# A change to a kernel

A Trainium2 kernel in raw Bass. Each change is traced through the code before it is run; then its result is given, and at the end why.

## The inputs

From the reference program:

~~~python
D_MODEL = 1024
BATCH = 1
SEQ = 256
DEPTH = 2
GRID_W = 64
CTX_LEN = 256
HEAD_DIM = 64
A_HEADS = 8
A_KV_HEADS = 2
B_HEADS = 8
NB_KH_MAX = 8
NB_KW = 16
C_HEADS = 16
C_KV_HEADS = 2
C_WINDOW = 128
Q_BLOCK = 128
D_FF = 2816
CONV_W = 3
ROPE_THETA = 10000.0
LN_EPS = 1e-5
RMS_EPS = 1e-6
NEG = -1e30
DN_ALPHA = (2 * DEPTH) ** 0.25
DN_BETA = (8 * DEPTH) ** -0.25
N_EVEN = (DEPTH + 1) // 2
N_ODD = DEPTH // 2
A_Q = A_HEADS * HEAD_DIM
A_KV = A_KV_HEADS * HEAD_DIM
B_W = B_HEADS * HEAD_DIM
EVEN_IN = A_Q + 2 * A_KV + 3 * B_W
EVEN_MIX = A_Q + B_W
C_Q = C_HEADS * HEAD_DIM
C_KV = C_KV_HEADS * HEAD_DIM
ODD_IN = C_Q + 2 * C_KV
ODD_MIX = C_Q
EPS = 1e-6
CONV_CH = 512
CONV_WIDTH = 31
N_HEADS = 8
V_DIM = 2 * HEAD_DIM
QK_W = N_HEADS * 2 * HEAD_DIM
ATTN_W = N_HEADS * V_DIM
ROPE_BASE = 10000.0
POOL_CH = 512
POOL_WINDOWS = (2, 4, 8, 16)
POOL_GROUP = POOL_CH // len(POOL_WINDOWS)
N_BRANCH = 3
D_FF_2 = -(-(8 * D_MODEL) // (3 * 256)) * 256
N_MOD = 6
COL_A = 0
def setup_inputs(seed=0):
    out = dict(first_inputs(seed))
    for name, value in second_inputs(seed + 1).items():
        if name != "x":
            out[name + "_2"] = value
    return out
def setup_inputs(seed=0):
    import zlib
    import numpy as np
    out = dict(_drawn_inputs(seed))
    spreads = {}
    factors = {'ctx': 4.601,
     'ada_b': 5.574,
     'ev_q_gain': 8.0,
     'ev_k_gain': 8.0,
     'ev_rpb': 8.0,
     'od_sink': 8.0,
     'ffn_conv_b': 8.0,
     'g_pre_mix_2': 6.291,
     'g_post_mix_2': 6.661,
     'b_gate_2': 8.0,
     'conv_b_2': 8.0,
     'conv_ln_g_2': 8.0,
     'conv_ln_b_2': 8.0,
     'lam_q1_2': 8.0,
     'lam_k1_2': 8.0,
     'lam_q2_2': 3.695,
     'lam_k2_2': 4.314,
     'subln_g_2': 8.0,
     'g_pre_ffn_2': 5.025,
     'g_post_ffn_2': 7.005}
    for name, (base, spread) in spreads.items():
        noise = np.random.default_rng([zlib.crc32(name.encode()), seed]).standard_normal(out[name].shape)
        drawn = base * np.exp(spread * noise) if base else spread * noise
        out[name] = __import__('jax').numpy.asarray(drawn.astype(out[name].dtype))
    for name, factor in factors.items():
        out[name] = (out[name] * factor).astype(out[name].dtype)
    return out
~~~

## The kernel

This version passes the check below. Parts that the changes do not touch are left out, as marked.

~~~python
from contextlib import ExitStack
import math
import numpy as np
import concourse.bass as bass
from concourse import mybir
F32 = mybir.dt.float32
F32R = mybir.dt.float32r
ALU = mybir.AluOpType
ACT = mybir.ActivationFunctionType
AX_X = mybir.AxisListType.X
P = 128
D = 1024
KC = D // P
S = 256
TOK = 2 * S
TT = TOK // P
HD = 64
FF = 2816
FC = FF // P
GRID_W = 64
# ... lines 21 to 36 left out
    at, out = 0, {}
# ... lines 38 to 41 left out
V1, NV1 = columns([("mod_b", 48), ("ln_g", 16), ("ln_b", 16), ("conv_w", 3 * 2 * FC), ("conv_b", 2 * FC),
# ... lines 43 to 53 left out
class Linear:
    def __init__(self, name, groups, tiles, n, emptied, kind="features", halved=True, source=None, first=0, skip=0):
        self.name, self.groups, self.tiles, self.n, self.kind, self.halved = name, groups, tiles, n, kind, halved
# ... lines 57 to 62 stand in the diff
    def halved_at(self, g):
        return self.halved
def plan_linears():
# ... lines 66 to 68 left out
    for l in range(2):
# ... lines 70 to 82 left out
        plan += [Linear(f"up1_{l}", 2 * FC, [8], n, "vector")]
# ... lines 84 to 87 left out
        else:
            plan += [Linear("down1_1", 8, DOWN, n, "scalar")]
    plan += [Linear(f"{k}_0_ctx", 8, [8], S, "scalar", source=f"{k}_0", first=S) for k in ("q", "v")]
    for l in range(2):
# ... lines 92 to 105 left out
        plan += [Linear(f"up2_{l}", 2 * FC, [8], n, ("scalar", "vector"))]
# ... lines 107 to 110 left out
        else:
            plan += [Linear("down2_1", 8, DOWN, n, "scalar")]
    slab, emptied, last, half = 0, {"scalar": 0, "vector": 0}, {0: None, 1: None}, 0
    for i, L in enumerate(plan):
        L.next = plan[i + 1] if i + 1 < len(plan) else None
        L.slab0, L.half0 = slab, half
        L.empty0 = dict(emptied)
        L.before = dict(last)
# ... lines 119 to 126 left out
SPARE = 11
def plan_spare():
    order, loads = {}, {}
    uses, last = [0] * SPARE, [0] * SPARE
    for parts, places in ((("1_1_0",), [("mix1_0", g, 3) for g in (4, 5, 6)] + [("mix1_0", 7, 2), ("up1_0", 3, 5)]),
                          (("2_1_0", "2_1_1"), [("merge_0", g, 1) for g in (5, 6, 7)] +
                           [("out_0", g, 2) for g in (4, 5, 6, 7)] + [("up2_0", 3, 21)]),
                          (("2_1_2",), [("merge_1", g, 1) for g in (5, 6, 7)] +
                           [("out_1", g, 2) for g in (4, 5, 6, 7)] + [("up2_1", 3, 5)])):
        slabs = iter([(part, k) for part in parts for k in range(16)])
        slot = 8
        for name, g, count in places:
            for _ in range(count):
                one = next(slabs)
                uses[slot] += 1
                order[one] = (len(order) + 1, slot, uses[slot], last[slot])
                last[slot] = len(order)
# ... lines 144 to 146 left out
def build(nc, T):
# ... lines 148 to 150 left out
    with ctx:
        def sem(name):
            return ctx.enter_context(nc.semaphore(name))
        bank = [ctx.enter_context(nc.psum_tensor(f"bank{i}", [P, 512], F32)) for i in range(8)]
# ... lines 155 to 159 left out
        def view(name, at, words, dt=F32):
            return nc.alloc_sbuf_tensor_at(name, [P, words], dt, offset=at)
        def sb(name, words):
            return view(name, region(words), words)
        R_H, R_L = region(KC * TOK), region(KC * TOK)
        R_1, R_2, R_C = region(24 * TOK), region(24 * TOK), region(8 * TOK)
        R_W, R_WH = region(RING * SLAB * P), region(RING * SLAB * P)
        X_ = sb("x", KC * TOK)
        BIG = view("big", R_1, 24 * TOK)
        QK_ = view("qk", R_2, 16 * TOK)
        VT_ = view("v_tokens", R_2 + 4 * 16 * TOK, TT * D)
        HF = view("h_space", R_H, KC * TOK)
        LF = view("l_space", R_L, KC * TOK)
        SC_ = view("conv_space", R_C, 8 * TOK)
        TMP_ = sb("tmp", 2 * TOK)
        RS_ = sb("rstd", TOK)
        raw = view("ring", R_W, RING * SLAB * P)
# ... lines 177 to 186 left out
        smax = sb("smax", NS)
        ssum = sb("ssum", NS)
# ... lines 189 to 203 stand in the diff
        FIRST = view("first_slabs", R_1, 16 * SLAB * P)
        spare = view("spare_slabs", R_1, SPARE * SLAB * P)
        VALUES1, VALUES2 = [SC[:, i, :] for i in range(2)], [G[:, 22 + i, :] for i in range(2)]
# ... lines 207 to 213 left out
        PW = S + 2 * POOL_PAD
        PADS = BIG[:, 0:12 * PW]
        PP = PADS[:, 0:8 * PW].rearrange("p (c s n) -> p c s n", c=4, s=2)
# ... lines 217 to 231 left out
        def vcol(layer, at, n=1):
            return vec[:, bass.ds(at + NV * (layer % 2), n)]
        first_landed = [sem(f"first_slab_landed{i}") for i in range(16)]
        first_rows, x_in = sem("first_mod_rows_done"), {0: sem("x_in0"), 2: sem("x_in2"), 4: sem("x_in4")}
        landed = [sem(f"slab_landed{i}") for i in range(RING)]
# ... lines 237 to 242 stand in the diff
        bias_in, lam_in = sem("bias_in"), sem("lam_in")
        silu_c, padded_clear, rows_clear, pick_ready = sem("silu_c_ready"), sem("padded_clear"), sem("mod_rows_clear"), sem("pick_ready")
# ... lines 245 to 264 left out
        hid_ready = sem("hidden_ready")
# ... lines 266 to 292 left out
        class At:
# ... lines 294 to 297 left out
            def full(self):
                return self.g * self.L.per + (self.L.per + self.L.slab0)
# ... lines 300 to 330 left out
        def turns(eng, L, body, ahead=None, between=None):
# ... lines 332 to 349 left out
        def begin(L, ahead, slabs=range(AHEAD_SLABS)):
# ... lines 351 to 354 left out
        def units_pair(qchunk, kchunk, chunk0, vcols, tiles, mask, sink, shared):
            out = []
            for c in range(8 if sink else 4):
                for qt in tiles:
# ... lines 359 to 362 left out
                    out.append(dict(
                        subs=[(G[rows, qchunk + c, qt * P:(qt + 1) * P], G[rows, kchunk + (0 if shared else c), keys])
                              for rows in halves],
                        T=keys.stop - keys.start, diff=False, sink=c if sink else None,
# ... lines 367 to 383 left out
        ATT = {
            "global": units_pair(0, 4, 0, 0, range(4), None, False, True),
            "near": units_pair(5, 9, 4, P, range(4), lambda h, qt: BIAS[:, h, qt, :], False, False),
            "window": units_pair(1, 0, 0, 0, range(2), lambda h, qt: MASKC[:, qt, :], True, True),
            "diff_0": units_diff(range(4)),
# ... lines 389 to 394 stand in the diff
            MODS[name] = (0, SC[:, 7, :], 0)
        for name in ("1_0_1", "1_0_2", "2_0_0"):
            MODS[name] = (0, SC[:, 6, :], 0)
# ... lines 398 to 411 left out
        for share, last in zip(TAP_SHARE, CONV_DONE):
            assert 3 * share["glu"] + 4 * share["p"] + 8 * share["q"] + 16 * share["kv"] + (last + 1) * share["gate"] >= 4 * (CONV_TAPS - 1)
        block = ctx.enter_context(nc.Block())
        @block.sync
        def _(sp):
# ... lines 417 to 421 left out
            for L in ORDER:
                w = T["w_" + L.source]
                def load(at):
                    for j in range(L.per):
                        n = at.g * L.per + (L.slab0 + j)
                        if not (isinstance(n, int) and n < RING):
                            sp.wait_ge(slab_done, n - (RING - 1))
# ... lines 429 to 438 left out
                        for one in SPARE_LOADS.get((L.name, at.g), ()) if isinstance(at.g, int) else ():
# ... lines 440 to 444 left out
                        if L.name == "ev_qk" and isinstance(n, int) and n == 1:
# ... lines 446 to 452 left out
        def _(pe):
            n = Tally()
            def linear(name, rhs, waits=(), extra=None, arriving=None, between=None):
# ... lines 456 to 458 left out
                def free(at):
                    if isinstance(at.g, int) and at.g < 2:
# ... lines 461 to 465 left out
                def slab(at, j):
                    if L.halved_at(at.u):
# ... lines 468 to 470 left out
                def tile(at, j, i, kc):
                    out = bank[at.u % 2][:, 0:L.n]
# ... lines 473 to 479 stand in the diff
                        ins = pe.matmul(out, wl[:, cols], high, start=False, stop=last)
                    else:
                        ins = pe.matmul(out, raw[:, cols], rhs(kc, at), start=first, stop=last)
                    if i == tiles - 1:
                        ins.then_inc(slab_done, 1)
                def arrived(kc):
                    pe.wait_ge(arriving[0], arriving[1] + kc + 1)
                def group(at):
                    opening = arriving is not None and isinstance(at.g, int) and at.g < 2
                    if opening and L.per == 1 and L.groups > 1:
# ... lines 490 to 495 left out
                        for kc in range(KC):
                            arrived(kc)
                            for one in pair:
                                tile(one, 0, kc, kc)
# ... lines 500 to 503 left out
                    kc = 0
                    for j in range(L.per):
                        slab(at, j)
                        for i in range(L.tiles_of(at.u, j)):
                            if opening and at.g == 0:
                                arrived(kc)
                            tile(at, j, i, kc)
                            kc += 1
# ... lines 512 to 523 left out
            def mod_slab(name, k):
# ... lines 525 to 528 left out
                mod_products(name, k, raw[:, at.slot(j):at.slot(j) + SLAB * P]).then_inc(slab_done, 1)
# ... lines 530 to 571 left out
            def value_turn(src, last, tiles):
                n["value"] += 1
                j = n["value"]
                pe.wait_ge(emptied["scalar"], last)
# ... lines 576 to 590 left out
            def attend(name):
# ... lines 592 to 612 left out
                def values(u):
# ... lines 614 to 617 left out
                    last = unit["T"] // P - 1
                    for t in range(last + 1):
                        for i, rows in enumerate(unit["rows"]):
                            p = probt[(sets * u + i) % len(probt)][:, t * P:(t + 1) * P]
                            if diff:
                                ins = pe.matmul(OUTB[:, 0:P], p, unit["v"][i][t], start=(t == 0), stop=(t == last))
                            else:
                                ins = pe.matmul(OUTB[rows, 0:P], unit["v"][i][t], p, start=(t == 0), stop=(t == last))
# ... lines 626 to 650 left out
            def coming():
                n["h"] += KC
                return h_ready, n["h"] - KC
            def of_h(w, first=0):
# ... lines 655 to 660 stand in the diff
            def seam_down(i):
                if i == 0:
# ... lines 663 to 684 left out
            for l in range(2):
                w = TOK if l == 0 else S
                if l == 0:
                    linear("ev_qk", of_h(TOK), arriving=coming())
# ... lines 689 to 703 left out
                else:
                    eq, ek = LIN["od_q"].empty0["scalar"], LIN["od_k"].empty0["scalar"]
                    def turn_chunks(chunks):
                        for j in chunks:
                            rope(G[:, j, 0:S], (emptied["scalar"], eq + j if j else ek + 1))
                    linear("od_q", of_h(S), chunk_ready(), between=seam_od)
                    linear("od_k", of_h(TOK), arriving=coming(), extra=lambda g: turn_chunks((1, 2)))
# ... lines 711 to 716 left out
                linear(f"mix1_{l}", lambda kc, at: (OH[:, kc, 0:w], OH[:, 8 + kc, 0:w]), arriving=coming())
# ... lines 718 to 723 left out
                else:
                    linear("k_0_ctx", of_h(S, S), chunk_ready(), between=seam_up)
# ... lines 726 to 732 stand in the diff
                    linear("down1_0_lat", of_f(S))
                    linear("down1_0_ctx", of_f(S, S), between=seam_down)
# ... lines 735 to 741 left out
            linear("q_0_ctx", of_h(S, S), extra=last_norm)
# ... lines 743 to 755 left out
            for l in range(2):
                w = TOK if l == 0 else S
                linear(f"glu_{l}", of_h(w), arriving=coming())
                linear(f"p_{l}", of_h(w))
                linear(f"q_{l}", of_h(S))
                eq, ek = (LIN[f"{k}_{l}"].empty0["scalar"] for k in ("q", "k"))
                linear(f"k_{l}", of_h(LIN[f"k_{l}"].n), extra=lambda g: rope(QK[:, g, 0:S], (emptied["scalar"], eq + g + 1)))
                values_by_token(f"v_{l}", VALUES2,
                                lambda g: rope(QK[:, 8 + g, 0:S], (emptied["scalar"], ek + g + 1)))
                for i in range(3):
                    linear(f"gate_{l}_{i}", of_h(w), extra=lambda g: conv_norm(8 * i + g, l, w))
                n["pool"] += 4
                linear(f"group_{l}", lambda kc, at: PM[:, at.g, 0:w], [(pool_ready, n["pool"])])
# ... lines 769 to 789 left out
                def branch_halves(kc, at):
                    c = 4 * (at.g % 2) + kc
                    return HH[:, c, 0:w], CL[:, c, 0:w]
                linear(f"branch_{l}", branch_halves, [(h_ready, halves - 4)], extra=head)
                for part in beside:
                    mod_turn(part)
                linear(f"merge_{l}", lambda kc, at: (OH[:, kc, 0:w], OH[:, 8 + kc, 0:w]), arriving=coming())
                for part in beside:
                    stored()
                linear(f"out_{l}", of_h(w), arriving=coming())
# ... lines 800 to 807 left out
                spare_slabs(part, range(2))
                square_stat(f"out_{l}", QK[:, 8:16, :], 3)
                spare_slabs(part, range(2, (15, 12)[l]))
# ... lines 811 to 823 stand in the diff
                    stored()
                    linear("down2_0_ctx", of_f(S, S))
                    linear("down2_0_lat", of_f(S), between=lambda i: bridge(i, S))
                    linear("k_1_ctx", of_h(S, S), arriving=coming(), between=lambda i: bridge(i, 0))
                    values_by_token("v_1_ctx", VALUES2, lambda g: bridge(8 + g, 0))
            square_stat("down2_1", O, 3)
        @block.scalar
        def _(act):
            n = Tally()
            def ahead(what):
                if what is None or not what[0].L.halved_at(what[0].u):
# ... lines 835 to 838 left out
                nc.scalar.copy(wh[:, cols], raw[:, cols]).then_inc(high_ready, 1)
            def products(name, body, between=None):
                turns(act, LIN[name], body, ahead, between)
            def copies(name, dst, scale=lambda g: False, after=None, between=None):
                L = LIN[name]
                def one(at):
                    act.wait_ge(slab_done, at.full())
# ... lines 846 to 850 left out
                    else:
                        ins = nc.scalar.copy(dst(at), src)
# ... lines 853 to 855 left out
                products(name, one, between)
            def values_by_token(name, spaces, beside=None, between=None):
                L = LIN[name]
                tiles, first = L.n // P, L.first // P
                def turned(c):
# ... lines 861 to 863 left out
                    nc.scalar.copy(VT[:, first:first + tiles, c * P:(c + 1) * P], src).then_inc(value_copied, 1)
                def one(at):
                    act.wait_ge(slab_done, at.full())
                    nc.scalar.copy(spaces[at.g % 2][:, 0:L.n], bank[at.u % 2][:, 0:L.n]).then_inc(emptied["scalar"], 1)
                    if beside is not None:
                        beside(at.g)
                    if at.g:
# ... lines 871 to 876 stand in the diff
                    act.wait_ge(first_rows, 1)
                elif (name, 15) in SPARE_ORDER:
                    act.wait_ge(spare_done, SPARE_ORDER[name, 15][0])
                else:
                    act.wait_ge(slab_done, At(LIN["mod" + name], 3, 1, None).full())
                nc.scalar.copy(space[:, 0:256], bank[b][:, 0:256]).then_inc(rows_copied, 1)
# ... lines 883 to 889 stand in the diff
                        ins = nc.scalar.activation(TMP[:, at.u % 2, s * S:s * S + S], bank[at.u % 2][:, i * S:i * S + S],
                                                   ACT.Copy, scale=MOD[:, k, bass.ds(at.g + (L.skip + gate), 1), s])
                    ins.then_inc(emptied["scalar"], 1)
                    if beside is not None:
                        beside(at.g)
                products(name, one, between)
# ... lines 896 to 906 left out
            def high(dst, src, count, w, ready=None):
                for c in range(count):
# ... lines 909 to 911 left out
                    nc.scalar.copy(dst(c)[:, 0:w], src(c)[:, 0:w]).then_inc(hh_ready, 1)
            def high_out(c):
                w = TOK if n["layer"] == 0 else S
                nc.scalar.copy(OH[:, c, 0:w], O[:, c, 0:w]).then_inc(hh_ready, 1)
            def modulate(l, k, kind, shift, ns, rooted, L=None, before=None):
                mine = range(ns) if rooted else range(ns - 1)
                for step in range(KC + 2):
# ... lines 919 to 938 left out
                    if c >= 0:
# ... lines 940 to 945 left out
                        nc.scalar.copy(HH[:, c, 0:ns * S], O[:, c, 0:ns * S]).then_inc(hh_ready, 1)
# ... lines 947 to 955 left out
                                     bias=vcol(vl, V1["ln_b"] + 8 * ln + c)).then_inc(x_ready, 1)
            def plain(name, y, sq, between=None):
# ... lines 958 to 964 stand in the diff
                products(name, one, between)
            def modulated(l, k, c, s):
# ... lines 967 to 971 left out
            def high_modulated(c, s):
# ... lines 973 to 975 left out
                nc.scalar.copy(HH[:, c, cols], O[:, c, cols]).then_inc(hh_ready, 1)
# ... lines 977 to 987 left out
            def seam_up_after(g):
                if g == 3:
                    root(3, S, 1.0 / D, 0)
                elif g in (5, 6):
                    chunks = range(4 * g - 20, 4 * g - 16)
                    modulated_seam(chunks, 0)
                    for c in chunks:
                        high_modulated(c, 0)
            def modulated_seam(chunks, s):
                cols = slice(s * S, s * S + S)
                for c in chunks:
# ... lines 999 to 1018 left out
            def seam_od_after(g):
                if g == 3:
                    root(7, S, 1.0 / D, 0, first=S)
                elif g in (5, 6):
                    chunks = range(4 * g - 20, 4 * g - 16)
# ... lines 1024 to 1026 left out
            def first_norm():
# ... lines 1028 to 1030 left out
                def high_normed(c):
# ... lines 1032 to 1036 left out
                    nc.scalar.copy(HH[:, c, :], O[:, c, :]).then_inc(hh_ready, 1)
# ... lines 1038 to 1050 left out
            def attend(name, finish, vl=0, opens=None):
# ... lines 1052 to 1071 left out
                def copy(u):
                    w = units[u]["T"]
                    for i in range(sets):
                        k = sets * u + i
                        act.wait_ge(tr_done, t0 + k + 1)
                        if u >= 2:
                            act.wait_ge(pv_done, u0 + u - 1)
                        nc.scalar.copy(probt[k % len(probt)][:, 0:w], bank[5 + k % 2][:, 0:w]).then_inc(pt_ready, 1)
# ... lines 1080 to 1108 left out
            for l in range(2):
# ... lines 1110 to 1165 left out
                def high_last(f, u, count):
                    act.wait_ge(prod_ready, count)
                    nc.scalar.copy(FH[:, bass.ds(f - 1, 1), 0:w], SC[:, u:u + 1, 0:w]).then_inc(fh_ready, 1)
                def conv3(at):
                    f, first = at.over(2), isinstance(at.g, int) and at.g < 2
                    act.wait_ge(slab_done, at.full())
                    if not (isinstance(at.g, int) and at.g < 4):
                        act.wait_ge(hid_ready, f + (n["hid"] - 1))
# ... lines 1174 to 1245 left out
            for l in range(2):
                w, ns = (TOK, 2) if l == 0 else (S, 1)
                def gate_half(at):
                    if at.u % 2 == 0:
                        act.wait_ge(slab_done, at.full())
# ... lines 1251 to 1260 left out
                def gate(first, i):
                    def one(at):
                        act.wait_ge(slab_done, at.full())
# ... lines 1264 to 1273 left out
                def scaled(at):
                    act.wait_ge(slab_done, at.full())
# ... lines 1276 to 1288 left out
                def high_branch(first):
                    for c in range(first, first + 4):
                        nc.scalar.copy(HH[:, c, 0:w], SC[:, c, 0:w]).then_inc(hh_ready, 1)
# ... lines 1292 to 1304 left out
                def scaled_head(at):
# ... lines 1306 to 1309 left out
                    nc.scalar.activation(OH[:, h, 0:w], bank[2 + h % 2][:, 0:w], ACT.Copy,
# ... lines 1311 to 1313 left out
                products(f"branch_{l}", scaled_head)
                def merged(at):
                    act.wait_ge(merge_step, n["merge"] + 8 + at.g + 1)
                    nc.scalar.copy(HH[:, at.g, 0:w], G[:, at.g, 0:w]).then_inc(hh_ready, 1)
                products(f"merge_{l}", merged)
# ... lines 1319 to 1326 left out
                L = LIN[f"up2_{l}"]
# ... lines 1328 to 1331 left out
                    mod_copy("2_1_1")
                def high_hidden(f, u, count):
                    act.wait_ge(emptied["vector"], count)
# ... lines 1335 to 1342 stand in the diff
                        if not (isinstance(at.g, int) and at.g < 2):
                            high_hidden(f, (at.u + 2) % 4, f + at.L.empty0["vector"])
                products(f"up2_{l}", silu_half)
                high_hidden(FC, 2, L.empty0["vector"] + FC)
                n["hid"] += FC
                plain(f"down2_{l}", HS, O)
# ... lines 1349 to 1359 left out
        def _(dve):
# ... lines 1361 to 1363 left out
            def ahead(what):
                if what is None or not what[0].L.halved_at(what[0].u):
                    return
                at, j = what
                dve.wait_ge(high_ready, at.halved(j))
                cols = slice(at.slot(j), at.slot(j) + at.L.tiles_of(at.u, j) * P)
# ... lines 1370 to 1375 stand in the diff
                V = (V1, V2)[block - 1]
                n["mod"] += 1
                dve.wait_ge(mod_turned, n["mod"])
# ... lines 1379 to 1381 left out
                for s in range(2):
                    src = columns_of(name).rearrange("p (j s) -> p j s", s=2)[:, :, s]
                    ins = v.tensor_tensor(MOD[:, k, rows, s], src, vcol(l, V["mod_b"] + 16 * i, 16), ALU.add)
# ... lines 1385 to 1387 left out
                for kind, j, gain in ((0, 8, "g_pre_mix"), (2, 16, "g_post_mix"), (1, 32, "g_pre_ffn"), (3, 40, "g_post_ffn")):
                    if not rows.start <= j < rows.stop:
                        continue
                    for s in range(2):
                        src, dst = MOD[:, k, j:j + 8, s], MD[:, kind, :, s]
                        if block == 1:
                            if kind < 2:
                                own.inc(v.tensor_scalar(dst, src, 1.0, None, ALU.add))
                            if (l, kind) in ((0, 1), (1, 0)) or (l, kind, s) == (1, 1, 0):
# ... lines 1397 to 1400 left out
                                own.inc(v.tensor_tensor(MD[:, 3, :, s], MD[:, 3, :, s], MOD[:, k, shift:shift + 8, s], ALU.add))
                        elif kind < 2:
                            own.inc(v.scalar_tensor_tensor(dst, src, 1.0, vcol(l, V[gain], 8), ALU.add, ALU.mult))
# ... lines 1404 to 1412 left out
            def modulate(l, k, kind, shift, ns, rooted, L=None, before=None):
                lag = 2 if before is not None else 0
                w = ns * S
                for step in range(KC + lag + 2):
# ... lines 1417 to 1419 left out
                    if 0 <= c < KC:
                        if rooted:
                            ins = v.tensor_tensor(O[:, c, 0:w], X[:, c, 0:w], RS_[:, 0:w], ALU.mult)
                        else:
# ... lines 1424 to 1428 left out
                            ins = v.tensor_scalar(O[:, c, cols], X[:, c, cols], MDS[:, l, kind, c, ns - 1:ns],
                                                  MOD[:, k, shift + c, ns - 1:ns], ALU.mult, ALU.add)
# ... lines 1431 to 1434 left out
                    if c >= 0:
                        n["hh"] += 1
                        dve.wait_ge(hh_ready, n["hh"])
                        v.tensor_tensor(HL[:, c, 0:w], O[:, c, 0:w], HH[:, c, 0:w].bitcast(F32),
                                        ALU.subtract).then_inc(h_ready, 1)
            def residual(name, beside=None, between=None):
# ... lines 1441 to 1446 stand in the diff
                    if beside is not None:
                        beside(at.g)
                products(name, one, between)
                n["row"] += L.groups
                dve.wait_ge(row_ready, n["row"])
            def centre(buf, chunks, w, scale):
                n["stat"] += 1
                dve.wait_ge(stat_done, n["stat"])
                for c in range(chunks):
                    v.scalar_tensor_tensor(buf[:, c, 0:w], bank[2][:, 0:w], -scale, buf[:, c, 0:w], ALU.mult,
                                           ALU.add).then_inc(cent_ready, 1)
                n["cent"] += chunks
                dve.wait_ge(cent_ready, n["cent"])
            def centre_seam(first, s, b):
# ... lines 1461 to 1464 left out
                for c in range(first, first + 4):
                    v.scalar_tensor_tensor(X[:, c, cols], bank[b][:, 0:S], -1.0 / D, X[:, c, cols], ALU.mult,
                                           ALU.add).then_inc(cent_ready, 1)
# ... lines 1468 to 1513 left out
            def low_modulated(c, s):
# ... lines 1515 to 1517 left out
                v.tensor_tensor(HL[:, c, cols], O[:, c, cols], HH[:, c, cols].bitcast(F32), ALU.subtract).then_inc(h_ready, 1)
# ... lines 1519 to 1522 left out
            def post_norm(l, k, y, chunks, s):
# ... lines 1524 to 1526 left out
                for i, c in enumerate(chunks):
                    own.wait(own.n - len(chunks) + 1 + i)
                    v.scalar_tensor_tensor(X[:, c, cols], y[:, c, cols], MDS[:, l, k, c, s:s + 1], X[:, c, cols],
                                           ALU.mult, ALU.add).then_inc(x_ready, 1)
                n["x"] += len(chunks)
            def first_norm():
# ... lines 1533 to 1537 left out
                for c in range(KC + 2):
                    if c < KC:
                        n["norm"] += 1
                        v.tensor_tensor(X[:, c, :], X[:, c, :], RS_[:, :], ALU.mult).then_inc(norm_ready, 1)
                        if c % 2 == 0:
                            dve.wait_ge(norm_ready, n["norm"])
                            v.tensor_scalar(O[:, c, cols], X[:, c, cols], MDS[:, 0, 2, c, 1:2], MDS[:, 0, 3, c, 1:2],
                                            ALU.mult, ALU.add).then_inc(t_ready, 1)
# ... lines 1546 to 1550 left out
            def rope(chunk):
# ... lines 1552 to 1556 left out
                v.tensor_tensor(chunk, chunk, t, ALU.add).then_inc(rope_done, 1)
# ... lines 1558 to 1560 left out
            def attend(name, lam=None, finish=None, opens=None):
# ... lines 1562 to 1580 left out
                def normalise(u):
# ... lines 1582 to 1596 left out
                    v.scalar_tensor_tensor(p1, p1, r1, p0, ALU.mult, ALU.add).then_inc(pr_ready, 1)
# ... lines 1598 to 1632 left out
            v.tensor_tensor(pick[:, :].rearrange("p (g h s) -> p g h s", g=4, h=2), quarters[:, 0, 0:4], quarters[:, 1, 0:4],
                            ALU.add).then_inc(pick_ready, 1)
# ... lines 1635 to 1641 left out
            for l in range(2):
                own.link(v.tensor_tensor(LAM[:, l, 0:2, :], LAM[:, l, 0:2, :], LAM[:, l, 2:4, :], ALU.mult))
                v.tensor_reduce(small[:, 2 + 2 * l:4 + 2 * l], LAM[:, l, 0:2, :], AX_X, ALU.add).then_inc(lam_ready, 1)
# ... lines 1645 to 1650 left out
            for l in range(2):
                w, ns = (TOK, 2) if l == 0 else (S, 1)
                n["layer"] = l
                if l == 0:
# ... lines 1655 to 1658 left out
                    def head_norm(at):
                        g = at.g
                        for h in range(2 * g, min(2 * g + 2, 8)):
                            v.tensor_tensor(BIAS[:, h, :, :], BIAS[:, h, :, :], MASKB, ALU.add).then_inc(bias_ready, 1)
# ... lines 1663 to 1708 left out
                def low_last(f, u, count):
                    dve.wait_ge(fh_ready, count)
                    v.tensor_tensor(FL[:, bass.ds(f - 1, 1), 0:w], SC[:, u:u + 1, 0:w],
                                    FH[:, bass.ds(f - 1, 1), 0:w].bitcast(F32), ALU.subtract).then_inc(hid_ready, 1)
                def conv3(at):
# ... lines 1714 to 1716 left out
                    v.scalar_tensor_tensor(y[:, :, 1:S], u[:, :, 0:S - 1], vcol(l, at.g + V1["conv_w"]),
                                           y[:, :, 1:S], ALU.mult, ALU.add).then_inc(tap_left, 1)
                    dve.wait_ge(tap_left, at.g + (n["tap"] + 1))
                    v.scalar_tensor_tensor(y[:, :, 0:S - 1], u[:, :, 1:S], vcol(l, at.g + (V1["conv_w"] + 4 * FC)),
                                           y[:, :, 0:S - 1], ALU.mult, ALU.add).then_inc(emptied["vector"], 1)
# ... lines 1722 to 1781 left out
            for l in range(2):
                w, ns = (TOK, 2) if l == 0 else (S, 1)
                minus_lam = small[:, 10 + l:11 + l]
                def unit(at):
                    if at.u % 2:
                        i = at.g // 2
                        dve.wait_ge(slab_done, at.full())
                        dve.wait_ge(*At(at.L, at.g - 1, (at.g - 1) % 4, None).emptied())
                        v.tensor_tensor(U[:, i, 0:ns, CONV_PAD:CONV_PAD + S], streams(bank[1][:, 0:w], ns),
                                        streams(TMP[:, i % 2, 0:w], ns), ALU.mult).then_inc(emptied["vector"], 1)
# ... lines 1792 to 1796 left out
                def first_tap(c):
                    dve.wait_ge(emptied["vector"], LIN[f"glu_{l}"].empty0["vector"] + c + 1)
                    v.tensor_scalar(cvs(c), U[:, c, 0:ns, 0:S], vcol(l, V2["conv_w"] + c * CONV_TAPS),
                                    vcol(l, V2["conv_b"] + c), ALU.mult, ALU.add).then_inc(tap_done, 1)
# ... lines 1801 to 1851 left out
                def low_merged(c):
                    low(lambda _: HL[:, c, :], lambda _: G[:, c, :], lambda _: HH[:, c, :], 1, w)
                def gate_product(at, c, space):
                    dve.wait_ge(slab_done, at.full())
# ... lines 1856 to 1861 left out
                    v.tensor_tensor(m, m, t, ALU.add).then_inc(merge_step, 1)
                def low_head(h):
                    n["hh"] += 1
                    dve.wait_ge(hh_ready, n["hh"])
                    v.scalar_tensor_tensor(OH[:, 8 + h, 0:w], bank[2 + h % 2][:, 0:w], small[:, 12:13],
                                           OH[:, h, 0:w].bitcast(F32), ALU.mult, ALU.subtract).then_inc(h_ready, 1)
# ... lines 1868 to 1872 left out
                products(f"branch_{l}", branch)
# ... lines 1874 to 1881 left out
                products(f"merge_{l}", merge)
                low_merged(7)
                n["merge"] += 16
                products(f"out_{l}")
                inverse(w)
                for c in range(KC + 1):
                    if c < KC:
                        own.inc(v.tensor_tensor(QK[:, c, 0:w], QK[:, c, 0:w], RS_[:, 0:w], ALU.mult))
                    if c:
                        own.wait(own.n - 1 if c < KC else own.n)
                        for s in range(ns):
                            cols = slice(s * S, s * S + S)
                            ins = v.scalar_tensor_tensor(X[:, c - 1, cols], QK[:, c - 1, cols], MDS[:, l, 2, c - 1, s:s + 1],
                                                         X[:, c - 1, cols], ALU.mult, ALU.add)
# ... lines 1896 to 1902 left out
                def low_last(f, u, count):
                    dve.wait_ge(fh_ready, count)
                    v.tensor_tensor(FL[:, bass.ds(f - 1, 1), 0:w], SC[:, u:u + 1, 0:w],
# ... lines 1906 to 1915 stand in the diff
                products(f"up2_{l}", hidden)
                low_last(FC, 2, n["fh"] + FC)
                n["fh"] += FC
# ... lines 1919 to 1925 stand in the diff
                    for c in range(4, KC):
                        low_modulated(c, 1)
                    products("k_1_ctx", between=lambda i: bridge(i, 0))
                    products("v_1_ctx", between=lambda i: bridge(8 + i, 0))
# ... lines 1930 to 1935 left out
        def _(pool):
# ... lines 1937 to 1947 left out
            wide = rpb.shape[2] // GRID_W
            for h in range(8):
                for qt in range(2):
                    for r in range(2):
                        row = 2 * qt + r
                        src = bass.AP(rpb.tensor, (h * 15 + 7 - row) * GRID_W * wide + wide // 2,
                                      [[wide - 1, GRID_W], [GRID_W * wide, 4], [1, GRID_W]])
                        dst = BIAS[GRID_W * r:GRID_W * r + GRID_W, h, qt, :].rearrange("p (k c) -> p k c", k=4)
                        pool.dma_start(dst, src).then_inc(bias_in, 16)
            def sum_rows(l, first):
# ... lines 1958 to 1960 left out
                own.link(g.tensor_tensor(acc, X[:, 0, 0:w], X[:, 1, 0:w], ALU.add))
                for c in range(2, KC - 1):
                    pool.wait_ge(row_ready, first + c + 1)
                    ins = g.tensor_tensor(acc, acc, X[:, c, 0:w], ALU.add)
# ... lines 1965 to 1967 left out
            def sum_squares(name, sq):
                L = LIN[name]
                acc = sq[:, 0, 0:L.n]
                for c in range(1, KC - 1):
                    pool.wait_ge(emptied["scalar"], L.empty0["scalar"] + c + 1)
                    ins = g.tensor_tensor(acc, acc, sq[:, c, 0:L.n], ALU.add)
# ... lines 1974 to 2035 left out
            for l in range(2):
# ... lines 2037 to 2040 left out
                for i in range(4):
                    pool.wait_ge(emptied["scalar"], L.empty0["scalar"] + i + 1)
                    src, width, last = PP[:, i, 0:ns, :], PW, 1
                    for d in range(i + 1):
# ... lines 2045 to 2047 left out
                        src, last = dst, 2 * last
# ... lines 2049 to 2078 left out
def kernel(**inputs):
# ... lines 2080 to 2117 left out
    for l in range(2):
# ... lines 2119 to 2124 left out
        wide = lambda v: np.broadcast_to(v, (P, v.shape[-1]))
# ... lines 2126 to 2136 left out
        for i, first in enumerate(GATES):
# ... lines 2138 to 2173 left out
    first = np.clip(col - 8, 0, GRID_W - 16)
# ... lines 2175 to 2189 left out
~~~

## The check

Each version is built for the chip and then run in the instruction-level simulator with its race detector on. The run must end, and the outputs must be finite and agree with the reference within bounds. A version can fail by a data race, a semaphore race, a deadlock, NaN or inf, wrong values, a read of memory that it has not written, or a refusal by the build. The simulator fills memory that was never written with NaN and refuses most reads of bytes that still belong to an earlier tile.

## Change 1, to the kernel above

~~~diff
--- before.py
+++ after.py
@@ -57,6 +57,7 @@
         self.emptied = emptied if isinstance(emptied, tuple) else (emptied, emptied)
         self.per = len(tiles)
         self.source, self.first, self.skip = source or name, first, skip
+        self.packed = name in ("down1_1", "up2_1", "down2_1")
         self.step = 8 if name.startswith("branch") else RING if self.per == 1 else 2
     def tiles_of(self, g, j):
         return self.tiles[j]
@@ -189,15 +190,15 @@
         srec = sb("srec", NS)
         ssink = sb("ssink", NS)
         assert where[0] <= nc.sbuf_usable_end
-        HH_, HL_ = view("h_high", R_H, KC * TOK, F32R), view("h_low", R_L, KC * TOK, F32R)
-        FH_, FL_ = view("f_high", R_1, FC * TOK, F32R), view("f_low", R_2, FC * TOK, F32R)
+        HB_, FB_ = view("h_halves", R_H, 2 * KC * TOK, F32R), view("f_halves", R_1, 48 * TOK, F32R)
         OHL = view("o_halves", R_2, 16 * TOK, F32R)
         CL_ = view("conv_low", R_C, 8 * TOK, F32R)
         wh, wl = view("w_high", R_WH, RING * SLAB * P, F32R), view("w_low", R_W, RING * SLAB * P, F32R)
         def chunks(t, c):
             return t[:, :].rearrange("p (c n) -> p c n", c=c)
         X, QK, G, SC = chunks(X_, KC), chunks(QK_, 16), chunks(BIG, 24), chunks(SC_, 8)
-        HH, HL, FH, FL, OH = chunks(HH_, KC), chunks(HL_, KC), chunks(FH_, FC), chunks(FL_, FC), chunks(OHL, 16)
+        HB, FB = (t[:, :].rearrange("p (h c n) -> p h c n", h=2, c=c) for t, c in ((HB_, KC), (FB_, 24)))
+        HH, HL, FH, FL, OH = HB[:, 0], HB[:, 1], FB[:, 0], FB[:, 1], chunks(OHL, 16)
         HS, O, CL = chunks(HF, KC), chunks(LF, KC), chunks(CL_, 8)
         CV, PM = SC[:, 0:4, :], SC[:, 4:8, :]
         TMP = chunks(TMP_, 2)
@@ -237,6 +238,7 @@
         slab_done = sem("slab_done")
         spare_landed = [sem(f"spare_slab_landed{i}") for i in range(SPARE)]
         spare_done = sem("spare_slab_done")
+        moved, summed = sem("packed_half_moved"), sem("packed_halves_summed")
         emptied = {"scalar": sem("banks_emptied_by_scalar"), "vector": sem("banks_emptied_by_vector")}
         act_step, dve_step, pool_step = sem("act_step"), sem("dve_step"), sem("pool_step")
         const_in, cvec_in, vec_in, mask_in, ctx_in = sem("const_in"), sem("cvec_in"), sem("vec_in"), sem("mask_in"), sem("ctx_in")
@@ -389,6 +391,9 @@
             "diff_1": units_diff(range(2)),
         }
         AHEAD = 2
+        SUMS = {"down1_1": 0, "up2_1": KC - 2, "down2_1": KC + 2 * FC - 4}
+        def side_by_side(at):
+            return at.L.packed and not (isinstance(at.g, int) and at.g < 2)
         MODS = {"2_0_1": (1, TMP[:, 0, :], 5), "2_0_2": (1, TMP[:, 1, :], 6),
                 "1_1_0": (5, SC[:, 7, :], 5), "2_1_1": (5, SC[:, 6, :], 5)}
         for name in ("1_1_1", "1_1_2"):
@@ -473,7 +478,16 @@
                     tiles = L.tiles_of(at.u, j)
                     cols = slice(at.slot(j) + i * P, at.slot(j) + (i + 1) * P)
                     first, last = kc == 0, j == L.per - 1 and i == tiles - 1
-                    if L.halved_at(at.u):
+                    if side_by_side(at):
+                        both = rhs(kc, at)
+                        wide = bank[at.u % 2][:, 0:2 * L.n]
+                        if first:
+                            pe.matmul(wide, wh[:, cols], both, start=True, stop=False)
+                            pe.matmul(out, wl[:, cols], both[:, 0, :], start=False, stop=False)
+                        else:
+                            pe.matmul(out, wl[:, cols], both[:, 0, :], start=False, stop=False)
+                            ins = pe.matmul(wide, wh[:, cols], both, start=False, stop=last)
+                    elif L.halved_at(at.u):
                         high, low = rhs(kc, at)
                         pe.matmul(out, wh[:, cols], high, start=first, stop=False)
                         pe.matmul(out, wh[:, cols], low, start=False, stop=False)
@@ -655,6 +669,14 @@
                 return lambda kc, at: (HH[:, kc, first:first + w], HL[:, kc, first:first + w])
             def of_f(w, first=0):
                 return lambda kc, at: (FH[:, kc, first:first + w], FL[:, kc, first:first + w])
+            def both_h(kc, at):
+                if not side_by_side(at):
+                    return HH[:, kc, 0:S], HL[:, kc, 0:S]
+                return HB[:, :, kc, 0:S]
+            def both_f(kc, at):
+                if not side_by_side(at):
+                    return FH[:, kc, 0:S], FL[:, kc, 0:S]
+                return FB[:, :, kc, 0:S]
             def stored():
                 n["mod"] += 1
                 pe.wait_ge(mod_stored, n["mod"])
@@ -726,7 +748,7 @@
                 linear(f"up1_{l}", of_h(w), arriving=coming())
                 if l == 0:
                     mod_turn("1_1_0")
-                linear(f"down1_{l}", of_f(w), arriving=(hid_ready, n["hid"]))
+                linear(f"down1_{l}", both_f if l == 1 else of_f(w), arriving=(hid_ready, n["hid"]))
                 n["hid"] += FC
                 if l == 0:
                     stored()
@@ -811,13 +833,13 @@
                 stat(lambda c: QK[:, 8 + c, 0:w], KC, w, sq_ready, 3, out_norm)
                 if l == 0:
                     spare_slabs("2_1_1", range(5, 16))
-                linear(f"up2_{l}", of_h(w), arriving=coming())
+                linear(f"up2_{l}", both_h if l == 1 else of_h(w), arriving=coming())
                 if l == 0:
                     mod_turn("2_1_0")
                     mod_turn("2_1_1")
                 else:
                     stored()
-                linear(f"down2_{l}", of_f(w), arriving=(hid_ready, n["hid"]))
+                linear(f"down2_{l}", both_f if l == 1 else of_f(w), arriving=(hid_ready, n["hid"]))
                 n["hid"] += FC
                 if l == 0:
                     stored()
@@ -871,6 +893,12 @@
                         turned(at.g - 1)
                 products(name, one, between)
                 turned(L.groups - 1)
+            def full(at, summed_too=True):
+                act.wait_ge(slab_done, at.full())
+                if side_by_side(at):
+                    nc.scalar.copy(TMP[:, at.u % 2, S:TOK], bank[at.u % 2][:, S:TOK]).then_inc(moved, 1)
+                    if summed_too:
+                        act.wait_ge(summed, at.g + (SUMS[at.L.name] - 1))
             def mod_copy(name):
                 b, space, _ = MODS[name]
                 if name == "1_0_0":
@@ -883,7 +911,7 @@
             def gated(name, k, gate, mine, beside=None, between=None):
                 L = LIN[name]
                 def one(at):
-                    act.wait_ge(slab_done, at.full())
+                    full(at)
                     if L.skip or not (isinstance(at.g, int) and at.g < 2):
                         act.wait_ge(row_ready, at.g + (n["row"] - 1))
                     for i, s in enumerate(mine):
@@ -958,7 +986,7 @@
                 L = LIN[name]
                 cols = slice(L.first, L.first + L.n)
                 def one(at):
-                    act.wait_ge(slab_done, at.full())
+                    full(at)
                     src, c = bank[at.u % 2][:, 0:L.n], at.g + L.skip
                     nc.scalar.copy(y[:, c, cols], src)
                     nc.scalar.activation(sq[:, c, cols], src, ACT.Square).then_inc(emptied["scalar"], 1)
@@ -1335,8 +1363,10 @@
                     nc.scalar.copy(FH[:, bass.ds(f - 1, 1), 0:w], SC[:, u:u + 1, 0:w]).then_inc(fh_ready, 1)
                 def silu_half(at):
                     f = at.over(2)
+                    if at.u % 2 and side_by_side(at):
+                        full(at, False)
                     if at.u % 2 == 0:
-                        act.wait_ge(slab_done, at.full())
+                        full(at)
                         if not (isinstance(at.g, int) and at.g < 4):
                             act.wait_ge(hid_ready, f + (n["hid"] - 1))
                         nc.scalar.activation(SC[:, at.u, 0:w], bank[0][:, 0:w], ACT.Silu).then_inc(emptied["scalar"], 1)
@@ -1370,6 +1400,10 @@
                 v.tensor_tensor(wl[:, cols], raw[:, cols], wh[:, cols].bitcast(F32), ALU.subtract).then_inc(low_ready, 1)
             def products(name, body=None, between=None):
                 turns(dve, LIN[name], body, ahead, between)
+            def add_halves(at):
+                dve.wait_ge(moved, at.g + (SUMS[at.L.name] - 1))
+                out = bank[at.u % 2][:, 0:S]
+                v.tensor_tensor(out, out, TMP[:, at.u % 2, S:TOK], ALU.add).then_inc(summed, 1)
             def mod_store(name):
                 block, l, i = (int(x) for x in name.split("_"))
                 k = 2 * (block - 1) + l
@@ -1441,6 +1475,8 @@
                 L = LIN[name]
                 cols = slice(L.first, L.first + L.n)
                 def one(at):
+                    if side_by_side(at):
+                        add_halves(at)
                     dve.wait_ge(*at.emptied())
                     xs = X[:, at.g + L.skip if L.skip else at.g, cols]
                     v.scalar_tensor_tensor(xs, xs, ALPHA, TMP[:, at.u % 2, cols], ALU.mult, ALU.add).then_inc(row_ready, 1)
@@ -1906,10 +1942,15 @@
                                     FH[:, bass.ds(f - 1, 1), 0:w].bitcast(F32), ALU.subtract).then_inc(hid_ready, 1)
                 def hidden(at):
                     f = at.over(2)
+                    if side_by_side(at):
+                        add_halves(at)
                     if at.u % 2:
                         if not (isinstance(at.g, int) and at.g < 2):
                             low_last(f, (at.u + 1) % 4, f + n["fh"])
-                        dve.wait_ge(slab_done, at.full())
+                        if side_by_side(at):
+                            dve.wait_ge(summed, at.g + (SUMS["up2_1"] - 1))
+                        else:
+                            dve.wait_ge(slab_done, at.full())
                         dve.wait_ge(emptied["scalar"], f + (at.L.empty0["scalar"] + 1))
                         v.tensor_tensor(SC[:, at.u - 1, 0:w], bank[1][:, 0:w], SC[:, at.u - 1, 0:w],
                                         ALU.mult).then_inc(emptied["vector"], 1)
@@ -1919,7 +1960,7 @@
                 if l == 0:
                     mod_store("2_1_0")
                     mod_store("2_1_1")
-                products(f"down2_{l}")
+                products(f"down2_{l}", lambda at: add_halves(at) if side_by_side(at) else None)
                 if l == 0:
                     products("down2_0_ctx")
                     products("down2_0_lat", between=lambda i: bridge(i, 1))
~~~

### Trace

1. The diff, hunk by hunk.
- `packed` is set for down1_1, up2_1 and down2_1.
- `HB_`/`FB_` are one view each over R_H+R_L and R_1+R_2; HH, HL, FH, FL become slices of them.
- New semaphores are `moved` and `summed`.
- `SUMS` and `side_by_side` are added; groups 0 and 1 stay on the old path.
- `tile` gets a 512-wide matmul into `bank[at.u % 2]`.
- `both_h`/`both_f` become the rhs in three `linear` calls.
- ScalarE gets `full`, which copies bank columns 256..511 to TMP columns 256..511; it is used in `gated`, `plain` and `silu_half`.
- VectorE gets `add_halves`, called in `residual`, `hidden` and the down2 `products`.

2. Views. KC*TOK = 4096 words, so `HB[:, 1]` starts at word 4096 from R_H. R_L is the next `region` of that size. `FB[:, 1]` starts at 24*512 = 12288 words, the size of R_1, hence at R_2, where FL was. Is there a gap between regions? The body of `region` is left out, but the sizes are whole multiples of 16 KiB and `FIRST` at R_1 already takes 16 slabs. With SLAB as 8 tiles, that is 16384 words, running on into R_2. Chunk stride stays 512, so every writer of HH, HL, FH and FL hits the old bytes.

3. Moving operand. `HB[:, :, kc, 0:S]` is [128, 2, 256] with step 4096; FB's step is 12288. Both fit the 16-bit step, and both steps stay in the partition inside one tensor. 512 moving columns into 512 fp32 fill one 2 KiB bank. The Trainium skill's PSUM page gives 512 fp32 columns as the limit of one matmul output. The output is written flat and the operand as 2x256, and the element counts agree.

4. Accumulation. First tile: `wide` with start=True clears the bank's bits and writes columns 0..511; then wl times high adds to 0..255. Middle tile (kc=5): wl to 0..255, wide to 0..511. Last: wide carries stop. Columns 0..255 hold wh·high + wl·high and 256..511 hold wh·low; their sum is the old three products. Is `ins` unset when `first` meets `i == tiles - 1`? up2 has 8 tiles in its slab and the three-product branch sets it otherwise. For down, 22 tiles go over several slabs; `DOWN` is left out, and only a first slab of one tile would expose it. The last matmul completes last on TensorE, so `slab_done` on it covers all reads and writes.

5. Counts. down1_1 packs g = 2..7, six groups. At g=2 the wait is 2+0-1 = 1, at g=7 it is 6. up2_1 has 44 groups, 42 packed, offset 6: g=2 waits for 7, g=43 for 48. down2_1's offset is 8+44-4 = 48: g=2 waits for 49, g=7 for 54. Only ScalarE increments `moved` and only VectorE `summed`, in order, and nothing clears either in the printed lines. Each threshold names exactly one group.

6. down1_1, g=2. ScalarE waits `slab_done`, copies bank 0's upper half to TMP[0, 256:512], increments `moved` to 1, then waits `summed` 1. VectorE waits `moved` 1, adds TMP to bank columns 0..255, increments `summed`. ScalarE then reads columns 0..255 and writes TMP[0, 0:256]; `residual` reads that after `at.emptied()`. Bank 0 therefore passes TensorE, ScalarE, VectorE, ScalarE, each step under a wait, and TensorE returns after group 2 is emptied. No two engines meet in it. The add takes one PSUM and one SBUF input and writes fp32, which the PSUM page permits.

7. Does the TMP upper half have another user? `residual` uses `cols` = 0:256 here, and `gated` writes s*S for the streams in `mine`; with L.n = 256 source columns that is stream 0. Printed mod copies take `space[:, 0:256]`. Earlier layer-0 users of the upper half precede the `hid_ready`/`h_ready` that TensorE waited on before group 0, and ScalarE's copy follows group 2's `slab_done`. The users in left-out lines cannot be checked, but any earlier VectorE one is ordered the same way.

8. Reuse of TMP in up2_1. At odd groups ScalarE calls `full(at, False)` and does not wait for `summed`. Can the copy at g=5 overwrite TMP[1] before the add of g=3 reads it? TensorE's group 5 needs bank 1 emptied by VectorE's product of group 3, which follows that add; besides, ScalarE at g=4 waits for `summed` of g=4, a later VectorE instruction whose increment covers the add of g=3. The hazard is closed twice.

9. Odd product. VectorE's add writes bank 1 and the product reads it next. The Trainium skill says the DRAIN after every DVE op does not make a same-engine read-after-write safe, so a wait or an explicit drain is needed: `dve.wait_ge(summed, at.g + (SUMS["up2_1"] - 1))` supplies the wait. Dropping `slab_done` there loses nothing, since `moved` was raised after ScalarE's wait on it.

10. Deadlock. up2_1, g=3: ScalarE moves and goes on. VectorE needs `moved` of 3, fh_ready for chunk 0 (raised in ScalarE's turn 2), and the silu of g=2. g=4: ScalarE waits `summed` of 4, which needs VectorE past g=3, all of whose needs are earlier ScalarE turns. `high_hidden(2, ...)` then waits for the product of g=3, also past. The two engines share `turns` with `ahead`, so slab halving is met in one order; its body is left out, but VectorE's `ahead` already depended on ScalarE's. In down2_1 ScalarE's turn g waits add g, which waits only that turn's own copy. The last group, g=7, is the same. No cycle appears.

11. Openings. For g=0 and 1 `both_h`/`both_f` return the pair and `tile` takes the `halved_at` branch; consumers take the old waits. The predicate depends only on `at.L` and `at.g`, so all engines agree. Chunks are all arrived before group 2, so reading both halves at once meets no unwritten byte.

12. Weighing. No fault was met. The riskiest access is the TMP upper half rewritten in up2_1's odd groups, closed by VectorE's `emptied` increment behind the add and by the `summed` wait at even groups. What remains is the builder's view of the 2x256 operand against a flat output, and the left-out `region` and `turns`. The forecast is a pass.

Verdict before the run: it passes the check (chance of passing: 82 in 100).

### Result

The version passed the check. It also gave the right result on a Trainium2 chip.

## Why change 1 passed

A near version read memory that it had not written, or went out of bounds:

~~~text
RuntimeError: Attempt to read data for sbuf tensor f_halves_81 (id: 38) accessed memory that's potentially conflicting with
  - f_high_74 (line 162, 
~~~

From that version to this one:

~~~diff
--- before.py
+++ after.py
@@ -191,16 +191,14 @@
         ssink = sb("ssink", NS)
         assert where[0] <= nc.sbuf_usable_end
-        HH_, HL_ = view("h_high", R_H, KC * TOK, F32R), view("h_low", R_L, KC * TOK, F32R)
-        FH_, FL_ = view("f_high", R_1, FC * TOK, F32R), view("f_low", R_2, FC * TOK, F32R)
+        HB_, FB_ = view("h_halves", R_H, 2 * KC * TOK, F32R), view("f_halves", R_1, 48 * TOK, F32R)
         OHL = view("o_halves", R_2, 16 * TOK, F32R)
         CL_ = view("conv_low", R_C, 8 * TOK, F32R)
         wh, wl = view("w_high", R_WH, RING * SLAB * P, F32R), view("w_low", R_W, RING * SLAB * P, F32R)
-        HB_, FB_ = view("h_halves", R_H, 2 * KC * TOK, F32R), view("f_halves", R_1, 48 * TOK, F32R)
         def chunks(t, c):
             return t[:, :].rearrange("p (c n) -> p c n", c=c)
         X, QK, G, SC = chunks(X_, KC), chunks(QK_, 16), chunks(BIG, 24), chunks(SC_, 8)
-        HH, HL, FH, FL, OH = chunks(HH_, KC), chunks(HL_, KC), chunks(FH_, FC), chunks(FL_, FC), chunks(OHL, 16)
+        HB, FB = (t[:, :].rearrange("p (h c n) -> p h c n", h=2, c=c) for t, c in ((HB_, KC), (FB_, 24)))
+        HH, HL, FH, FL, OH = HB[:, 0], HB[:, 1], FB[:, 0], FB[:, 1], chunks(OHL, 16)
         HS, O, CL = chunks(HF, KC), chunks(LF, KC), chunks(CL_, 8)
-        HB, FB = (t[:, :].rearrange("p (h c n) -> p h c n", h=2, c=c) for t, c in ((HB_, KC), (FB_, 24)))
         CV, PM = SC[:, 0:4, :], SC[:, 4:8, :]
         TMP = chunks(TMP_, 2)
~~~

The easiest place to break is the operand that `both_f` and `both_h` return: `FB[:, :, kc, 0:S]` and `HB[:, :, kc, 0:S]` read the high and low halves through one view. The halves are written by the copies and subtractions into `FH`, `FL`, `HH` and `HL`.

In this version `FH` is `FB[:, 0]` and `FL` is `FB[:, 1]`, and likewise for `HB`, so writer and reader use one tensor. The line that does it is `HH, HL, FH, FL, OH = HB[:, 0], HB[:, 1], FB[:, 0], FB[:, 1], chunks(OHL, 16)`.

The near version kept `f_high` and `f_low` as separate views and laid `f_halves` over them. The message names a read of `f_halves` in conflict with `f_high`: the bytes still belonged to the tensor written under the other name. The first packed read is down1_1's third group, which reads `FB`; `h_halves` would come only with up2_1, and its refusal was not run.

The deciding rule is the check's own, shown by the message: most reads of bytes, this one among them, must go through the tensor that wrote them. The near version's chip behaviour was not run.

The rest holds by counts: `SUMS` of 0, 6 and 48 match 6, 42 and 6 packed groups, and `summed` orders the bank between the add and its readers.

The trace in hindsight. The forecast was right. Steps 5 to 9 decided it: the `moved` and `summed` thresholds (1 to 6, 7 to 48, 49 to 54) recount correctly, and each rewrite of TMP's upper half follows the add that read it.

Step 2 tested only addresses ("every writer of HH, HL, FH and FL hits the old bytes"). It did not ask under which tensor the bytes are written and read, which is what the near version failed on, though step 1 had noted the slices.

Steps 2, 4, 7 and 10 leaned on left-out lines: `region`, `DOWN`, other TMP users and `turns`. The pass settles these for the simulator, and the 2x256 operand against a flat output is accepted by the build; the chip run also gave the right result.

To carry over. When a change adds a wider view so that one operand spans two buffers, check that the writers also go through that view, because this checker refuses most reads of bytes written under another tensor's name even at the right addresses.
